# A change to a kernel

A Trainium2 kernel in raw Bass. Each change is traced through the code before it is run; then its result is given, and at the end why.

## The inputs

From the reference program:

~~~python
D_MODEL = 2048
BATCH = 1
SEQ = 256
DEPTH = 1
HEAD_DIM = 64
N_HEADS_SWA = 16
N_KV_SWA = 2
N_HEADS_FOX = 16
WINDOW = 128
BLOCK = 128
D_FF = 5632
CONV_WIDTH = 3
EPS = 1e-6
D_SWA = N_HEADS_SWA * HEAD_DIM
D_KV_SWA = N_KV_SWA * HEAD_DIM
D_FOX = N_HEADS_FOX * HEAD_DIM
D_MIX = D_SWA + D_FOX
D_IN = D_SWA + 2 * D_KV_SWA + 3 * D_FOX + N_HEADS_FOX
CTX_LEN = 256
GRID_W = 64
N_Q_HEADS = D_MODEL // (2 * HEAD_DIM)
N_KV_HEADS = N_Q_HEADS // 4
ATTN_WIDTH = N_Q_HEADS * HEAD_DIM
KV_WIDTH = N_KV_HEADS * HEAD_DIM
POOL_WINDOWS = (2, 4, 8, 16)
POOL_GROUPS = len(POOL_WINDOWS)
POOL_WIDTH = D_MODEL - ATTN_WIDTH
POOL_GROUP_DIM = POOL_WIDTH // POOL_GROUPS
MIX_WIDTH = ATTN_WIDTH + POOL_WIDTH
IN_WIDTH = ATTN_WIDTH + 2 * KV_WIDTH + POOL_WIDTH
D_FF_2 = 4 * D_MODEL
ROPE_BASE = 10000.0
N_MOD = 6
NEG_INF = -1e30
_drawn_inputs = setup_inputs
def setup_inputs(seed=0):
    out = dict(first_inputs(seed))
    for name, value in second_inputs(seed + 1).items():
        if name != "x":
            out[name + "_2"] = value
    return out
def setup_inputs(seed=0):
    import zlib
    import numpy as np
    out = dict(_drawn_inputs(seed))
    spreads = {}
    factors = {'conv_b': 3.515,
     'ctx_2': 6.005,
     'norm_attn_w_2': 8.0,
     'norm_mlp_w_2': 8.0,
     'b_ada_2': 2.928,
     'attn_sink_2': 8.0,
     'pool_scale_2': 4.858,
     'final_norm_w_2': 2.91}
    for name, (base, spread) in spreads.items():
        noise = np.random.default_rng([zlib.crc32(name.encode()), seed]).standard_normal(out[name].shape)
        drawn = base * np.exp(spread * noise) if base else spread * noise
        out[name] = __import__('jax').numpy.asarray(drawn.astype(out[name].dtype))
    for name, factor in factors.items():
        out[name] = (out[name] * factor).astype(out[name].dtype)
    return out
~~~

## The kernel

This version passes the check below. Parts that the changes do not touch are left out, as marked.

~~~python
from contextlib import ExitStack
import numpy as np
import concourse.bass as bass
from concourse import mybir
F32 = mybir.dt.float32
F32R = mybir.dt.float32r
ALU = mybir.AluOpType
ACT = mybir.ActivationFunctionType
AX_X = mybir.AxisListType.X
P = 128
TOK = 256
NB = TOK // P
D = 2048
KT = D // P
DH = 64
# ... lines 16 to 18 left out
CK = N // P
LOADK = 4
STEPK = 2
# ... lines 22 to 35 left out
PG = 256
# ... lines 37 to 49 left out
FIRST_LOAD, FIRST_EVAC = {}, {}
_l = _e = 0
for _name, _n, _per in PHASES:
    FIRST_LOAD[_name], FIRST_EVAC[_name] = _l, _e
# ... lines 54 to 84 left out
        lo, hi = np.clip(q - w // 2, 0, TOK), np.clip(q - w // 2 + w, 0, TOK)
        pool[:, g, :] = ((s >= lo) & (s < hi)) / (hi - lo).astype(np.float32) - (s == q)
    return t, np.ascontiguousarray(pool.reshape(NB, P, len(WINDOWS) * TOK).transpose(1, 0, 2))
def build(nc, a):
    ctx = ExitStack()
# ... lines 90 to 95 left out
    KB_ = 1024
# ... lines 97 to 118 left out
    w_hi = place("w_hi", [P, 4, STEPK, N], "whi", dt=F32R)
    w_lo = place("w_lo", [P, 4, STEPK, N], "wlo", dt=F32R)
    h_both = place("h_both", [P, 2, KT, TOK], "h", dt=F32R)
    h_hi, h_lo = h_both[:, 0], h_both[:, 1]
# ... lines 123 to 135 left out
    conv = place("conv", [P, CK, TOK], "tmp", 4 * KB_)
# ... lines 137 to 170 left out
    ident, qscale = consts[:, 0:P], consts[:, P:P + 8]
    select = nc.alloc_sbuf_tensor_at("select", [P, HEADS], F32R, offset=small_at[0])
    small_at[0] += 64
    gains = small("gains", [P, 88])
    convw = small("convw", [P, 4, CTS])
    bada = small("bada", [P, 96])
    adac = small("adac", [P, 8, KT])
    ada_part = small("ada_part", [P, 2])
    comb = small("comb", [P, KT])
# ... lines 180 to 187 left out
    rstd = small("rstd", [P, 4])
# ... lines 189 to 205 left out
    G = ctx.enter_context(nc.psum_tensor("G", [P, 4, N], F32))
    T = ctx.enter_context(nc.psum_tensor("T", [P, 4, N], F32))
    def sem(name):
        return ctx.enter_context(nc.semaphore(name))
    x_in = [sem(f"x_in{g}") for g in range(4)]
    xt_in = [sem(f"xt_in{q}") for q in range(8)]
    table_in, vec_in, vec2_in, misc_in = sem("table_in"), sem("vec_in"), sem("vec2_in"), sem("misc_in")
    raw_full = [sem(f"raw_full{i}") for i in range(8)]
    hi_ready, lo_ready, step_done = sem("hi_ready"), sem("lo_ready"), sem("step_done")
    bank_evac = sem("bank_evac")
    turned, up_read, low_copied = sem("turned"), sem("up_read"), sem("low_copied")
    base_ready, tap1, gelu_done, conv_used, a_first, a_ready = (
        sem("base_ready"), sem("tap1"), sem("gelu_done"), sem("conv_used"), sem("a_first"), sem("a_ready"))
    silu_e = sem("silu_e")
    ada_full = [sem("ada_full0"), sem("ada_full1")]
    ada_used, ada_biased, cond_in, silu_done, silu_in = (
        sem("ada_used"), sem("ada_biased"), sem("cond_in"), sem("silu_done"), sem("silu_in"))
# ... lines 223 to 228 stand in the diff
        sem("row_full"), sem("x_again"), sem("ctx_in"), sem("tab1_in"), sem("tab2_in"), sem("pool_in"), sem("final_in"))
    y_zero, v_ones, va_ready, vb_ready, v2_ready = (
        sem("y_zero"), sem("v_ones"), sem("va_ready"), sem("vb_ready"), sem("v2_ready"))
    z_ready, e_ready, e1_ready, l_ready, lf_ready, c_done, c_ready = (
        sem("z_ready"), sem("e_ready"), sem("e1_ready"), sem("l_ready"), sem("lf_ready"), sem("c_done"), sem("c_ready"))
    qk_turned, qk_act, qk_dve = sem("qk_turned"), sem("qk_act"), sem("qk_dve")
    s_ready, es_in, masked, es_ready, p_ready, pt_turned, pt_act, pt_dve, pt_used, o_evac = (
        sem("s_ready"), sem("es_in"), sem("masked"), sem("es_ready"), sem("p_ready"), sem("pt_turned"),
        sem("pt_act"), sem("pt_dve"), sem("pt_used"), sem("o_evac"))
    r_ready, r_wide, wide_copied = sem("r_ready"), sem("r_wide"), sem("wide_copied")
    dup_ready, rope_done, pooled_mm, pooled_ev = (
        sem("dup_ready"), sem("rope_done"), sem("pooled_mm"), sem("pooled_ev"))
    g_turned, g_copied, g_stored = sem("g_turned"), sem("g_copied"), sem("g_stored")
    out_ready, out_act, out_stored = sem("out_ready"), sem("out_act"), sem("out_stored")
# ... lines 243 to 245 left out
        return w.rearrange("(t p) n -> p t n", p=P)
    w_in1, w_out1, w_down1 = tiles(a["w_in"][0]), tiles(a["w_out"][0]), tiles(a["w_down"][0])
    w_up1 = a["w_up"][0].rearrange("(t p) (two f) -> p t two f", p=P, two=2)
    w_in2, w_out2 = tiles(a["w_in_2"][0]), tiles(a["w_out_2"][0])
    w_up2, w_down2 = tiles(a["w_mlp_up_2"][0]), tiles(a["w_mlp_down_2"][0])
    w_ada = a["w_ada_turned"].rearrange("(m p) k -> p m k", p=P)
    def tokens(t):
        return t[0].rearrange("(b p) n -> p b n", p=P)
    PRE_MIX, GRP, PRE_FFN, NORM_A, NORM_M, POOL_S = [16 * i for i in range(6)]
# ... lines 255 to 261 stand in the diff
    SQUARED = {"in1": 8, "out1a": 12, "out1b": 16, "y1": 24, "up1": 32, "ctx": 44, "y2": 55, "in2": 56, "up2": 64, "final": 72}
    UNITS = 8
    UCOLS = 2 * P
    def bank(q):
        return T[:, q % 4, :]
    def split_tmp(q):
        return conv[:, 2 * (q % 2):2 * (q % 2) + 2, :].rearrange("p a b -> p (a b)")
    def pair_of(t, q):
        return t[:, 2 * q:2 * q + 2, :].rearrange("p a b -> p (a b)")
    def twice(src, n):
        return src.rearrange("p (g d) -> p g d", d=DH).unsqueeze(2).broadcast_to([P, n, 2, DH])
# ... lines 273 to 278 left out
    def up_set(c):
        return T if c % 2 else G
# ... lines 281 to 286 left out
    def _(sp):
# ... lines 288 to 291 left out
        def load(l, src, d=0):
# ... lines 293 to 350 left out
        for b in range(NB):
            for half in range(2):
                cols = slice(half * 1024, half * 1024 + 1024)
# ... lines 354 to 437 left out
    def _(act):
# ... lines 439 to 441 left out
        def square(src, total, out=junk):
# ... lines 443 to 446 left out
        def squares(g, src, out=junk, sums=sq):
# ... lines 448 to 460 left out
            def scale(q):
                cols = slice(q * UCOLS, q * UCOLS + UCOLS)
                act.activation(dst[:, 0, cols], src[:, 0, cols], ACT.Copy, scale=r(q)).then_inc(xn_act, 1)
            return scale
        def high(name, q, gain, hi, k0=0):
            act.wait_ge(prep_turned, TURNED[name] + q + 1)
            if gain is None:
                ins = act.activation(pair_of(hi, q), bank(q), ACT.Copy)
            else:
                for j in range(2):
                    k = 2 * q + j
                    ins = act.activation(hi[:, k, :], bank(q)[:, TOK * j:TOK * j + TOK], ACT.Copy,
                                         scale=gain[:, k - k0:k - k0 + 1])
            ins.then_inc(prep_hi, 1)
        def high_shifted(name, q, gain, shift, hi):
            act.wait_ge(prep_turned, TURNED[name] + q + 1)
            if q >= 2 or name == "in2":
                act.wait_ge(h_ready, PREP[name] + q - 1)
            for j in range(2):
                k = 2 * q + j
                ins = act.activation(split_tmp(q)[:, TOK * j:TOK * j + TOK], bank(q)[:, TOK * j:TOK * j + TOK], ACT.Identity,
                                     scale=gain[:, k:k + 1], bias=shift[:, k:k + 1])
            ins.then_inc(tmp_act, 1)
            act.wait_ge(tmp_act, SHIFTED[name] + q + 1)
            act.activation(pair_of(hi, q), split_tmp(q), ACT.Copy).then_inc(prep_hi, 1)
        def hi(s, d=0, width=N):
            act.wait_ge(raw_full[s % 8], 32 * (s // 8 + 1) + d * 4)
            if s >= 4:
                act.wait_ge(step_done, s - 3 + d)
            act.activation(w_hi[:, s % 4, :, 0:width], raw[:, s % 8, :, 0:width],
                           ACT.Copy).then_inc(hi_ready, 1)
# ... lines 492 to 510 left out
        s0 = 2 * FIRST_LOAD["in1"]
# ... lines 512 to 532 left out
        s0 = 2 * FIRST_LOAD["in1"]
# ... lines 534 to 580 left out
        def exps1(j):
            for i in range(2):
                n = 2 * j + i
                act.wait_ge(masked, n + 1)
                act.activation(sm1[:, n % 4, 0:P], sm1[:, n % 4, 0:P], ACT.Exp, scale=-1.0,
                               bias=nm[:, j % 4, 2 * i:2 * i + 1])
                act.activation(sm1[:, n % 4, P:3 * P], sm1[:, n % 4, P:3 * P], ACT.Exp, scale=-1.0,
                               bias=nm[:, j % 4, 2 * i + 1:2 * i + 2]).then_inc(p_ready, 1)
# ... lines 589 to 596 left out
        scale = scale_rows(o1, o1, lambda q: rstd[:, q // 4 * NB:q // 4 * NB + 1])
# ... lines 598 to 617 left out
        s0 = 2 * FIRST_LOAD["out1"]
# ... lines 619 to 636 left out
        for c in range(4):
# ... lines 638 to 641 left out
            if c < 3:
                act.wait_ge(step_done, s0 + 8 * c + 8)
                squares(c, lambda b: G[:, 2 * (c % 2) + b, :])
        act.wait_ge(block_done, 1)
        square(G[:, 2, :], sq[:, 0, 3:4])
        block_root("y1", 0)
        act.wait_ge(step_done, s0 + 32)
        square(G[:, 3, :], sq[:, 1, 3:4])
        block_root("y1", 1)
        def new_squares(name):
            def take(g):
# ... lines 653 to 682 stand in the diff
            evac(lambda b: y[:, b, c * N:c * N + N], c % 2, s=s)
        def post1(u, tile, du=0, dt=0):
            def taps():
                act.wait_ge(turned, u + 1 + du)
                if u >= 1:
                    act.wait_ge(conv_used, u + du)
                for j in range(CK):
                    t = (tile + j) if j < 2 else (CT1 + tile + j - 2)
                    ins = act.activation(conv[:, j, :], tt(0)[:, j, :], ACT.Identity,
                                         scale=convw[:, 2, bass.ds(t + dt, 1)], bias=convw[:, 3, bass.ds(t + dt, 1)])
                ins.then_inc(base_ready, 1)
            def gelu():
                act.wait_ge(up_read, u + 1 + du)
                act.activation(conv[:, 0:2, :], conv[:, 0:2, :], ACT.Gelu_apprx_tanh).then_inc(gelu_done, 1)
            return taps, gelu
        def y_squares(c):
            act.wait_ge(bank_evac, FIRST_EVAC["down1c"] + 2 * c + 2)
# ... lines 700 to 734 left out
        for g, n in zip("abc", UPS1):
            s0, u0 = 2 * FIRST_LOAD["up1" + g], UP0["up1" + g]
# ... lines 737 to 769 left out
        scale = scale_rows(x, y, lambda q: rstdx[:, 0:1])
# ... lines 771 to 775 left out
        s0 = 2 * FIRST_LOAD["in2"]
# ... lines 777 to 852 left out
        def exps2(j):
            for i in range(2):
                u = 2 * j + i
                act.wait_ge(masked, 32 + u + 1)
                act.activation(sm2[:, u % 4, :], sm2[:, u % 4, :], ACT.Exp, scale=-1.0,
                               bias=nm[:, j // 2 % 4, 2 * i + j % 2:2 * i + j % 2 + 1],
# ... lines 859 to 879 left out
        for g in range(4):
            act.wait_ge(pooled_mm, g + 1)
            act.activation(pooled[:, 2 * g:2 * g + 2, :], G[:, g, :].rearrange("p (a n) -> p a n", a=2),
                           ACT.Copy).then_inc(pooled_ev, 1)
        s0 = 2 * FIRST_LOAD["out2"]
        for q in range(4, UNITS):
            hi(s0 + q - 1)
            high("out2", q, gains[:, POOL_S:], a_hi, 8)
        for c in range(4):
            if c == 0:
                his(s0 + 7, 4)
            else:
                if c == 3:
                    sqrt_table()
                body(s0 + 8 * c, n=7 if c == 3 else 8)
                new_squares("out2")(c - 1)
        for b in range(NB):
# ... lines 897 to 903 stand in the diff
            def low_parts():
                act.wait_ge(step_done, s + 8 * c + 8 + d)
                act.wait_ge(bank_evac, e + 2 * c + de)
                for part in range(2):
                    act.activation(u_buf[:, part, :].rearrange("p (t n) -> p t n", n=TOK),
                                   up_set(c)[:, 2 * part:2 * part + 2, TOK:2 * TOK], ACT.Copy).then_inc(low_copied, 1)
            def high_part():
                act.wait_ge(up_read, u + c + 1 + du)
                act.activation(a_hi[:, 4 * c:4 * c + 4, :], conv[:], ACT.Copy).then_inc(a_first, 1)
            return low_parts, high_part
        def group2(s, e, u, d=0, de=0, du=0, begun=False, last=False):
            for c in range(4):
                if c == 0 and begun:
# ... lines 917 to 923 left out
        group2(s0, e0, u0, begun=True)
# ... lines 925 to 936 left out
    def _(dve):
        chain = [0]
        def link(ins):
            chain[0] += 1
            ins.then_inc(vchain, 1)
            dve.wait_ge(vchain, chain[0])
        def lo(s, d=0, width=N):
            if s >= STEPS:
                return
            dve.wait_ge(hi_ready, s + 1 + d)
            dve.tensor_tensor(w_lo[:, s % 4, :, 0:width], raw[:, s % 8, :, 0:width],
                              w_hi[:, s % 4, :, 0:width].bitcast(F32), ALU.subtract).then_inc(lo_ready, 1)
# ... lines 949 to 951 left out
        def ada_op(run, k, d=0, dt=0):
# ... lines 953 to 964 left out
            for c in conds:
                col = adac[:, part + 6 * c, at_:at_ + 1] if static else ada_part[:, at_ % 2:at_ % 2 + 1]
                bias = bada[:, part * KT + at_:part * KT + at_ + 1] if static else 0.0
# ... lines 968 to 975 left out
        def root(name, dst, width=D, at=0, parts=slice(0, 4), keep=None, sums=sq, meanwhile=None):
            k = STAT[name]
            cols = slice(at, at + NB)
# ... lines 979 to 991 left out
        def block_recip(name, b, dst):
            dve.wait_ge(root_ready, STAT[name] + b + 1)
            dve.reciprocal(dst[:, b:b + 1], ssq[:, 4 + b:5 + b]).then_inc(rstd_ready, 1)
            dve.wait_ge(rstd_ready, STAT[name] + b + 1)
        def scale_rows(src, dst, r, blocks=(1,)):
            def scale(q, blocks=blocks):
                cols = slice(q * UCOLS, q * UCOLS + UCOLS)
                for b in blocks:
                    ins = dve.tensor_scalar(dst[:, b, cols], src[:, b, cols], r(q, b), None, ALU.mult)
                ins.then_inc(xn_dve, 1)
            return scale
        def low(name, q, gain, hi, lo_out, k0=0):
            dve.wait_ge(prep_hi, PREP[name] + q + 1)
            if gain is None:
                ins = dve.tensor_tensor(pair_of(lo_out, q), bank(q), pair_of(hi, q).bitcast(F32), ALU.subtract)
            else:
                for j in range(2):
                    k = 2 * q + j
                    ins = dve.scalar_tensor_tensor(out=lo_out[:, k, :], in0=bank(q)[:, TOK * j:TOK * j + TOK],
                                                   scalar=gain[:, k - k0:k - k0 + 1], in1=hi[:, k, :].bitcast(F32),
                                                   op0=ALU.mult, op1=ALU.subtract)
            ins.then_inc(h_ready, 1)
        def low_shifted(name, q, hi, lo_out):
            dve.wait_ge(prep_hi, PREP[name] + q + 1)
            dve.tensor_tensor(pair_of(lo_out, q), split_tmp(q), pair_of(hi, q).bitcast(F32), ALU.subtract).then_inc(h_ready, 1)
        dve.memset(ones_col[:], 1.0)
        dve.wait_ge(vec_in, 16)
        s0 = 2 * FIRST_LOAD["in1"]
        def first_low(q):
            dve.wait_ge(prep_hi, PREP["in1"] + q + 1)
            for k in (2 * q, 2 * q + 1):
                ins = dve.scalar_tensor_tensor(out=h_lo[:, k, :], in0=xt[:, k, :], scalar=gains[:, PRE_MIX + k:PRE_MIX + k + 1],
# ... lines 1024 to 1051 left out
        def forget():
            dve.wait_ge(bank_evac, 2 * NARROW + 2)
            for b in range(NB):
                ins = dve.tensor_tensor(ct8[:, b, :], p1[:, b, FB:FB + HEADS], bforget[:], ALU.add)
# ... lines 1056 to 1066 left out
        def forget_rows():
# ... lines 1068 to 1073 left out
            for c0, n in ((0, P), (P, TOK)):
                ins = dve.scalar_tensor_tensor(out=cT[32:48, c0:c0 + n], in0=T[32:48, 3, 0:n], scalar=-1 / SCALE,
# ... lines 1076 to 1137 left out
        scale = scale_rows(o1, o1, lambda q, b: rstd[:, q // 4 * NB + b:q // 4 * NB + b + 1])
# ... lines 1139 to 1162 left out
        s0 = 2 * FIRST_LOAD["out1"]
# ... lines 1164 to 1174 left out
        def weighed(c, b, banks=G):
            dve.tensor_tensor(y[:, b, c * N:c * N + N], banks[:, 2 * (c % 2) + b, :], row[:, c * N:c * N + N],
                              ALU.mult).then_inc(bank_evac, 1)
        tile = 0
        for c in range(4):
# ... lines 1180 to 1186 left out
            if c == 3:
                partial_means("y1")
            if c < 3:
                dve.wait_ge(squared, SQUARED["out1b"] + 2 * c + 2)
                for b in range(NB):
                    weighed(c, b)
        def residual_block(q, b, z=None):
            cols = slice(q * UCOLS, q * UCOLS + UCOLS)
            return dve.scalar_tensor_tensor(out=x[:, b, cols], in0=y[:, b, cols] if z is None else z(b),
                                            scalar=rstd[:, b:b + 1], in1=x[:, b, cols], op0=ALU.mult, op1=ALU.add)
        def residual(q, z=None, blocks=(0, 1)):
# ... lines 1198 to 1240 stand in the diff
            for k in range(k0, n):
                lo(s + 3 + k, d)
                if post and k in (2, 3):
                    post[k - 2]()
                for a, op in zip(at, adas):
                    if a == k:
                        ada_op(*op)
        def post1(u, tile, a_tile, du=0, dt=0):
            def taps():
                dve.wait_ge(base_ready, u + 1 + du)
                for tap in (1, 0):
                    k = 2 - tap
                    for j in range(CK):
                        t = (tile + j) if j < 2 else (CT1 + tile + j - 2)
                        ins = dve.scalar_tensor_tensor(out=conv[:, j, k:TOK], in0=tt(0)[:, j, 0:TOK - k],
                                                       scalar=convw[:, tap, bass.ds(t + dt, 1)], in1=conv[:, j, k:TOK],
# ... lines 1257 to 1275 left out
        def times_row(c):
# ... lines 1277 to 1279 left out
            cols = slice(c * N, c * N + N)
# ... lines 1281 to 1320 left out
        for g, n, run_up, run_down in (("a", 8, 4, 5), ("b", 8, 7, 8), ("c", 6, 9, None)):
            s0, u0 = 2 * FIRST_LOAD["up1" + g], UP0["up1" + g]
            first, each = {"a": (2, 4), "b": (4, 4), "c": (1, 3)}[g]
            begun = {"a": [(3, 0), (3, 1)], "b": [(6, 0), (6, 1)], "c": []}[g]
# ... lines 1325 to 1365 left out
        def y2_root():
# ... lines 1367 to 1372 left out
            for more in (sums[:, NB:2 * NB], xx[:]):
                for b in range(NB):
                    ins = dve.scalar_tensor_tensor(out=sums[:, b:b + 1], in0=sums[:, b:b + 1], scalar=r[:, b:b + 1],
# ... lines 1376 to 1389 left out
        s0 = 2 * FIRST_LOAD["in2"]
# ... lines 1391 to 1445 left out
        def rotate(b, first, heads, done, between):
# ... lines 1447 to 1450 left out
            for s in range(2):
                ins = dve.tensor_tensor(rot5[:, :, :, s, :], qk5[:, :, :, 1 - s, :],
# ... lines 1453 to 1524 left out
        s0 = 2 * FIRST_LOAD["out2"]
# ... lines 1526 to 1528 left out
        for c in range(4):
# ... lines 1530 to 1534 left out
            cols = slice(c * N, c * N + N)
            if c < 3:
                dve.wait_ge(step_done, s0 + 8 * c + 8)
                for b in range(NB):
                    weighed(c, b)
                dve.wait_ge(bank_evac, FIRST_EVAC["out2"] + 2 * c + 2)
                dve.tensor_tensor(x[:, :, cols], x[:, :, cols], y[:, :, cols], ALU.add).then_inc(x_new, 1)
            else:
                combine(comb, NORM_M, 4)
                partial_means("up2")
                for b in range(NB):
                    if b == 0:
                        dve.wait_ge(block_done, 3)
                    else:
                        dve.wait_ge(step_done, s0 + 32)
                    weighed(c, b)
                    dve.wait_ge(bank_evac, FIRST_EVAC["out2"] + 6 + b + 1)
                    dve.tensor_tensor(x[:, b, cols], x[:, b, cols], y[:, b, cols], ALU.add).then_inc(x_new, 1)
        def normed(q, blocks):
            cols = slice(q * UCOLS, q * UCOLS + UCOLS)
# ... lines 1555 to 1566 stand in the diff
                    dve.wait_ge(low_copied, 2 * (u + c - UP0["mlp2"]) + part + 1 + 2 * du)
                    dve.tensor_tensor(conv[:, 2 * part:2 * part + 2, :], up_set(c)[:, 2 * part:2 * part + 2, 0:TOK],
                                      u_buf[:, part, :].rearrange("p (t n) -> p t n", n=TOK), ALU.add).then_inc(bank_evac, 1)
                dve.wait_ge(bank_evac, e + 2 * c + 2 + de)
                dve.scalar_tensor_tensor(out=conv[:], in0=conv[:], scalar=0.0, in1=conv[:],
                                         op0=ALU.max, op1=ALU.mult).then_inc(up_read, 1)
            def low_part():
                dve.wait_ge(a_first, u + c + 1 + du)
                dve.tensor_tensor(a_lo[:, 4 * c:4 * c + 4, :], conv[:], a_hi[:, 4 * c:4 * c + 4, :].bitcast(F32),
                                  ALU.subtract).then_inc(a_ready, 1)
            return squared_relu, low_part
        def group2(s, e, u, d=0, de=0, du=0, first=0, dk=0, dt=0, begun=False, last=False):
            for c in range(4):
                body(s + 8 * c, d, post2(e, u, c - 1, de, du) if c else None,
                     adas=[(ADA_LAST, first + 2 * c + k, dk, dt) for k in range(2)], k0=5 if begun and c == 0 else 0)
            if begun:
                dve.wait_ge(y_zero, 1)
            for c in range(4):
# ... lines 1585 to 1592 left out
                cols = slice(c * N, c * N + N)
# ... lines 1594 to 1602 left out
        def gated(c):
            cols = slice(c * N, c * N + N)
# ... lines 1605 to 1607 left out
            ins = dve.tensor_tensor(x[:, :, cols], x[:, :, cols], y[:, :, cols], ALU.add)
# ... lines 1609 to 1619 left out
        s0, e0, u0 = 2 * FIRST_LOAD["mlp2"], FIRST_EVAC["mlp2"], UP0["mlp2"]
        group2(s0, e0, u0, begun=True)
# ... lines 1622 to 1625 left out
        for b in range(NB):
            cols = slice(3 * N, 4 * N)
# ... lines 1628 to 1641 left out
    def _(pe):
        def step(s, parity, acts, kt, first, last, ready=None, d=0, width=N, banks=G):
# ... lines 1644 to 1647 left out
            for j in range(STEPK):
                wh, wl = w_hi[:, s % 4, j, 0:width], w_lo[:, s % 4, j, 0:width]
                for n, (hi, lo) in enumerate(acts):
                    for b in range(NB):
                        out = banks[:, 2 * (parity if n == 0 else 1) + b, 0:width]
                        ah, al = hi[:, kt + j, b * P:b * P + P], lo[:, kt + j, b * P:b * P + P]
# ... lines 1654 to 1656 left out
                        mm = pe.matmul(out, al, wh, start=False, stop=l)
            mm.then_inc(step_done, 1)
        def up_steps(s, k0, k1, banks, ready, d=0):
            for k in range(k0, k1):
                pe.wait_ge(hi_ready, s + k + 1 + d)
                pe.wait_ge(*ready(k))
                for j in range(STEPK):
                    kt = STEPK * k + j
                    for t in range(CK):
                        pe.matmul(banks[:, t, :].rearrange("p (a n) -> p a n", n=TOK), w_hi[:, (s + k) % 4, j, P * t:P * t + P],
                                  h_both[:, :, kt, :], start=kt == 0, stop=False)
                pe.wait_ge(lo_ready, s + k + 1 + d)
                for j in range(STEPK):
                    kt = STEPK * k + j
                    for t in range(CK):
                        mm = pe.matmul(banks[:, t, 0:TOK], w_lo[:, (s + k) % 4, j, P * t:P * t + P], h_hi[:, kt, :],
                                       start=False, stop=kt == KT - 1)
                mm.then_inc(step_done, 1)
# ... lines 1675 to 1677 left out
        def steps(s, k0, k1, parity, acts, ready, e=None, d=0, de=0, per=8, width=N):
            if k0 == 0 and e is not None and not (isinstance(e, int) and e <= 0):
                pe.wait_ge(bank_evac, e + de)
            for k in range(k0, k1):
                step(s + k, parity, acts, STEPK * k, k == 0, k == per - 1, ready(k), d, width)
        def prepped(name):
            return lambda k: (h_ready, PREP[name] + k + 1)
        H, A = [(h_hi, h_lo)], [(a_hi, a_lo)]
        def turn(name, src, q):
            if name in NORMED:
                if name != "up2":
                    pe.wait_ge(xn_act, NORMED[name] + q + 1)
                pe.wait_ge(xn_dve, NORMED[name] + q + 1)
            if name == "up1":
                pe.wait_ge(x_new, X_NEW[name] + q + 1)
            if q >= 4:
                pe.wait_ge(h_ready, PREP[name] + q - 3)
            for j in range(2):
                for b in range(NB):
                    mm = pe.transpose(bank(q)[:, TOK * j + b * P:TOK * j + b * P + P],
                                      src[:, b, (2 * q + j) * P:(2 * q + j + 1) * P], ident)
            mm.then_inc(prep_turned, 1)
# ... lines 1700 to 1713 stand in the diff
                    if b == 0:
                        pe.wait_ge(hi_ready, s + k + 1)
                        pe.wait_ge(lo_ready, s + k + 1)
                        pe.wait_ge(*ready(kt // STEPK + k))
                    for j in range(STEPK):
                        wh, wl = w_hi[:, (s + k) % 4, j, :], w_lo[:, (s + k) % 4, j, :]
                        hi, lo = acts
                        ah, al = (t[:, kt + STEPK * k + j, b * P:b * P + P] for t in (hi, lo))
                        last = k == n - 1 and j == STEPK - 1
                        pe.matmul(banks[:, 2 + b, :], ah, wh, start=False, stop=False)
                        pe.matmul(banks[:, 2 + b, :], ah, wl, start=False, stop=False)
                        mm = pe.matmul(banks[:, 2 + b, :], al, wh, start=False, stop=last)
                    if b == 1:
                        mm.then_inc(step_done, 1)
                if b == 0:
                    mm.then_inc(block_done, 1)
        def keep_busy(n, bank_=2):
            for _ in range(n):
                pe.transpose(G[:, bank_, 0:P], ident, ident)
        pe.wait_ge(table_in, 16)
        keep_busy(16)
        s0, r = 2 * FIRST_LOAD["in1"], prepped("in1")
# ... lines 1736 to 1738 left out
        def turn1_qk(g):
# ... lines 1740 to 1744 left out
            for j, col in enumerate(QK[4 * g:4 * g + 4]):
                for b in range(NB):
                    src = p1[:, b, col:col + P] if col >= 0 else dup1[:, b, -1 - col].rearrange("p a d -> p (a d)")
                    mm = pe.transpose(tt(g % 2)[:, j, b * P:b * P + P], src, ident)
# ... lines 1749 to 1756 left out
        def scores1(j):
# ... lines 1758 to 1767 left out
            for blk, (c0, w) in enumerate(((0, P), (P, 2 * P))):
                for i in range(2):
# ... lines 1770 to 1772 left out
                    rows = slice(DH * i, DH * i + DH)
                    mm = pe.matmul(G[:, (n + 2) % 4, c0:c0 + w], qk1(q)[rows, 0, P * blk:P * blk + P], qk1(k)[rows, 0, 0:w],
# ... lines 1775 to 1788 left out
        def turn_p(n, src, width):
            pe.wait_ge(p_ready, n + 1)
            for c in range(width // P):
                mm = pe.transpose(T[:, n % 2, P * c:P * c + P], src[:, P * c:P * c + P], ident)
# ... lines 1793 to 1830 left out
        s0, e0, r = 2 * FIRST_LOAD["out1"], FIRST_EVAC["out1"], prepped("out1")
# ... lines 1832 to 1841 left out
        def turn_up(u, e, d=0, du=0, de=0):
            pe.wait_ge(bank_evac, e + de)
            if u >= 1:
                pe.wait_ge(up_read, u + du)
            for j in range(CK):
                for b in range(NB):
                    mm = pe.transpose(tt(0)[:, j, b * P:b * P + P], u_buf[:, b, P * j:P * j + P], ident)
            mm.then_inc(turned, 1)
        for g, n in zip("abc", UPS1):
            s0, e0, u0, r = 2 * FIRST_LOAD["up1" + g], FIRST_EVAC["up1" + g], UP0["up1" + g], prepped("up1")
            sd, ed = 2 * FIRST_LOAD["down1" + g], FIRST_EVAC["down1" + g]
            per = 8 if n == 8 else 6
            def ready(k, u0=u0):
                return a_ready, u0 + k + 1
            def up_pair(s, e, u, d, de, du, tail=False, begun=2):
                for c in range(2):
                    steps(s + 8 * c, 2 if c else begun, 8, c, H, r, d=d)
                    if tail and c == 1:
                        steps(sd, 0, 2, 0, A, ready, ed - 2, per=per)
                    else:
                        steps(s + 8 * c + 8, 0, 2, 1 - c, H, r, e + 2 * c, d, de)
# ... lines 1863 to 1871 stand in the diff
            with pe.Fori(0, n // 2 - 2) as i:
                up_pair(s0 + 16, e0 + 4, u0 + 2, i * 16, i * 4, i * 2)
            up_pair(s0 + 8 * n - 16, e0 + 2 * n - 4, u0 + n - 2, 0, 0, 0, tail=True)
            for c in range(3 if n == 6 else 4):
                steps(sd + per * c, 2 if c == 0 else 0, per, c % 2, A, ready, ed + 2 * (c - 1), per=per)
                if c == 1 and g == "c":
                    pe.wait_ge(ada_used, ADA_BASE[ADA_LAST])
                    pe.transpose(T[0:KT, 3, 0:P], adac[:, 2, :], ident).then_inc(g_turned, 1)
        s0, e0, r = 2 * FIRST_LOAD["in2"], FIRST_EVAC["in2"], prepped("in2")
        def down_step(k):
            steps(s0 - 6, k, k + 1, 1, A, ready, e0 - 4, per=6)
        def ctx_step(k):
            steps(s0, k, k + 1, 0, H, prepped("ctx"), e0 - 2)
        def in2_step(k):
            steps(s0 + 8, k, k + 1, 1, A, r, e0)
        turn("ctx", cx, 0)
# ... lines 1888 to 1926 left out
        def turn_qk(g):
# ... lines 1928 to 1930 left out
            for j in range(4):
                for b in range(NB):
                    out = tt((7 + g) % 2)[:, j, b * P:b * P + P]
                    if g < 2:
                        src = p2[:, b, Q2 + P * (4 * g + j):Q2 + P * (4 * g + j + 1)]
                    else:
                        kv = 2 * (g - 2) + j // 2
                        src = dup2[:, NB * (j % 2) + b, kv].rearrange("p a d -> p (a d)")
                    mm = pe.transpose(out, src, ident)
# ... lines 1940 to 1953 left out
        def scores2(j):
# ... lines 1955 to 1959 left out
            for i in range(2):
                rows = slice(DH * i, DH * i + DH)
                mm = pe.matmul(G[:, (2 * j + i) % 4, :], q2t[rows, t, P * blk:P * blk + P], k2t[rows, t // 2, :],
# ... lines 1963 to 1970 left out
        def pv2(j):
# ... lines 1972 to 1975 left out
            for c in range(4):
                for i in range(2):
                    mm = pe.matmul(T[DH * i:DH * i + DH, 2 + t % 2, P * blk:P * blk + P], vx2[:, c, t // 2, :],
# ... lines 1979 to 1981 left out
            if blk:
                pe.wait_ge(r_ready, t + 1)
                for k in range(2):
                    for i in range(2):
                        mm = pe.matmul(T[DH * i:DH * i + DH, 2 + t % 2, TOK + P * k:TOK + P * k + P],
# ... lines 1987 to 1999 left out
        for g in range(4):
            for c in range(2):
                for b in range(NB):
                    q0 = b * (P - max(WINDOWS) // 2)
                    mm = pe.matmul(G[:, g, TOK * c + q0:TOK * c + TOK], p2[:, b, U2 + PG * g + P * c:U2 + PG * g + P * c + P],
# ... lines 2005 to 2008 left out
        def mix(q):
            g = q - 4
            for dt in range(2):
                for c in range(2):
                    mm = pe.matmul(bank(q)[:, TOK * dt:TOK * dt + TOK], pool_w[:, g, c, P * dt:P * dt + P], pooled[:, 2 * g + c, :],
                                   start=c == 0, stop=c == 1)
            mm.then_inc(prep_turned, 1)
        s0, e0, r = 2 * FIRST_LOAD["out2"], FIRST_EVAC["out2"], prepped("out2")
# ... lines 2017 to 2025 left out
        s0, e0, u0, r = 2 * FIRST_LOAD["mlp2"], FIRST_EVAC["mlp2"], UP0["mlp2"], prepped("up2")
        def group2(s, e, u, d=0, de=0, du=0, begun=0, last=False):
            def ready(k):
                return a_ready, u + k // 2 + 1 + du
            for c in range(4):
                if begun == 0 or c:
                    pe.wait_ge(bank_evac, e + (-4, 0, 2, 4)[c] + de)
                up_steps(s + 8 * c, 0 if c else begun, 8, up_set(c), r, d)
            for c in range(4):
                pe.wait_ge(bank_evac, e + (6, 6, 8, 8)[c] + de)
                first = s + 32 + 8 * c
                if last and c == 0:
                    pe.wait_ge(ada_used, ADA_END[ADA_RUNS[ADA_LAST][0]])
                    pe.transpose(G[0:KT, 3, 0:P], adac[:, 5, :], ident).then_inc(g_turned, 1)
                    down_steps(first, 0, 8, c, ready)
                elif last and c == 1:
                    pe.wait_ge(g_copied, 2)
                    down_steps(first, 0, 8, c, ready)
                elif last and c == 3:
                    down_steps(first, 0, 4, c, ready)
                    last_steps(first + 4, A[0], 8, ready, 4, down_set(c))
# ... lines 2047 to 2054 stand in the diff
        group2(s0 + 64 * (GROUPS2 - 1), e0 + 16 * (GROUPS2 - 1), u0 + 4 * (GROUPS2 - 1), last=True)
    ctx.close()
NAMES = ["x", "c_2", "c_ctx_2", "w_in", "b_forget", "sinks", "w_out", "post_mix_g", "w_up", "w_down", "post_ffn_g", "ctx_2",
         "w_in_2", "attn_sink_2", "pool_w_2", "w_out_2", "w_mlp_up_2", "w_mlp_down_2", "final_norm_w_2"]
VECTORS = ["pre_mix_g", "grp_swa_g", "grp_fox_g", "pre_ffn_g", "norm_attn_w_2", "norm_mlp_w_2", "pool_scale_2",
           "conv_w", "conv_b", "b_ada_2"]
def kernel(**inputs):
    import concourse.bacc as bacc
    from concourse.bass_utils import run_bass_kernel_spmd
# ... lines 2064 to 2066 left out
    w_ada_turned = np.asarray(inputs["w_ada_2"])[0].T
    vectors = [np.asarray(inputs[n]).reshape(-1, P) for n in VECTORS]
    columns = np.concatenate(vectors, axis=0).T
    x_turned = np.asarray(inputs["x"])[0].T.reshape(KT, P, TOK).transpose(1, 0, 2).reshape(P, KT * TOK)
# ... lines 2071 to 2079 left out
~~~

## The check

Each version is built for the chip and then run in the instruction-level simulator with its race detector on. The run must end, and the outputs must be finite and agree with the reference within bounds. A version can fail by a data race, a semaphore race, a deadlock, NaN or inf, wrong values, a read of memory that it has not written, or a refusal by the build. The simulator fills memory that was never written with NaN and refuses most reads of bytes that still belong to an earlier tile.

## Change 1, to the kernel above

~~~diff
--- before.py
+++ after.py
@@ -223,6 +223,7 @@
     squared, mean_ready, root_ready, rstd_ready = sem("squared"), sem("mean_ready"), sem("root_ready"), sem("rstd_ready")
     xn_act, xn_dve, prep_turned, tmp_act, tmp_dve, prep_hi, h_ready = (
         sem("xn_act"), sem("xn_dve"), sem("prep_turned"), sem("tmp_act"), sem("tmp_dve"), sem("prep_hi"), sem("h_ready"))
+    half_rows, half_turned, half_hi, half_ready = sem("half_rows"), sem("half_turned"), sem("half_hi"), sem("half_ready")
     x_new, crossed, block_done = sem("x_new"), sem("crossed"), sem("block_done")
     vchain = sem("vchain")
     row_full, x_again, ctx_in, tab1_in, tab2_in, pool_in, final_in = (
@@ -255,7 +256,7 @@
     PREP = {"in1": 0, "out1": 8, "up1": 16, "ctx": 24, "in2": 32, "out2": 40, "up2": 48}
     TURNED = {"out1": 0, "up1": 8, "ctx": 16, "in2": 24, "out2": 28, "up2": 36}
     NORMED = {"out1": 0, "ctx": 8, "in2": 16, "up2": 24}
-    SHIFTED = {"ctx": 0, "in2": 8, "up2": 16}
+    SHIFTED = {"ctx": 0, "in2": 8, "up2": 15}
     X_NEW = {"up1": 0, "in2": 8, "out2": 16, "final": 21}
     STAT = {"in1": 0, "out1a": 1, "out1b": 2, "y1": 3, "up1": 5, "ctx": 6, "y2": 7, "in2": 8, "up2": 9, "final": 11}
     MEAN = {"in1": 0, "out1a": 1, "out1b": 2, "y1": 3, "up1": 4, "ctx": 5, "y2": 6, "in2": 7, "up2": 8, "final": 9}
@@ -653,30 +654,24 @@
                 act.wait_ge(x_new, X_NEW[name] + g + 1 if name != "up1" else X_NEW[name] + 2 * g + 2)
                 squares(g, lambda b: x[:, b, g * N:g * N + N])
             return take
-        def begin(s, high, scale=lambda q: None):
-            scale(0)
-            scale(1)
-            high(0)
-            scale(2)
-            high(1)
-            scale(3)
-            high(2)
-            scale(4)
-            hi(s + 2)
-            scale(5)
-            high(3)
-            high(4)
-            scale(6)
-            scale(7)
-            hi(s + 3)
-            high(5)
-            hi(s + 4)
-            high(6)
-            hi(s + 5)
-            high(7)
-            hi(s + 6)
-            hi(s + 7)
-        begin(2 * FIRST_LOAD["up1a"], lambda q: high("up1", q, gains[:, PRE_FFN:], h_hi))
+        def up1_high_half(q, b):
+            for k in (2 * q, 2 * q + 1):
+                ins = act.activation(h_hi[:, k, b * P:b * P + P], T[:, b, P * k:P * k + P], ACT.Copy,
+                                     scale=gains[:, PRE_FFN + k:PRE_FFN + k + 1])
+            return ins
+        def up1_high(q):
+            high("up1", q, gains[:, PRE_FFN:], h_hi)
+        s0 = 2 * FIRST_LOAD["up1a"]
+        act.wait_ge(half_turned, 1)
+        up1_high_half(1, 0).then_inc(half_hi, 1)
+        act.wait_ge(prep_turned, TURNED["up1"] + 2)
+        up1_high_half(0, 1).then_inc(prep_hi, 1)
+        up1_high_half(1, 1).then_inc(prep_hi, 1)
+        hi(s0 + 2)
+        for q in range(2, 7):
+            up1_high(q)
+            hi(s0 + q + 1)
+        up1_high(7)
         def up_evac(c, e, d, func):
             evac(lambda b: u_buf[:, b, :], c % 2, func, s=e, d=d, scaled=func == ACT.Copy)
         def first_down(c, s):
@@ -897,7 +892,31 @@
             act.wait_ge(x_new, X_NEW["out2"] + 3 + b + 1)
             square(x[:, b, 3 * N:4 * N], sq[:, b, 3:4])
             block_root("up2", b)
-        begin(2 * FIRST_LOAD["mlp2"], lambda q: high_shifted("up2", q, comb, adac[:, 3, :], h_hi))
+        def up2_high(q):
+            high_shifted("up2", q, comb, adac[:, 3, :], h_hi)
+        def up2_high_half(b):
+            for k in range(2):
+                ins = act.activation(h_hi[:, k, b * P:b * P + P], bank(3 * b)[:, P * k:P * k + P], ACT.Identity,
+                                     scale=comb[:, k:k + 1], bias=adac[:, 3, k:k + 1])
+            return ins
+        s0 = 2 * FIRST_LOAD["mlp2"]
+        act.wait_ge(half_turned, 2)
+        up2_high_half(0).then_inc(half_hi, 1)
+        act.wait_ge(prep_turned, TURNED["up2"] + 1)
+        up2_high_half(1).then_inc(prep_hi, 1)
+        up2_high(1)
+        hi(s0 + 2)
+        up2_high(2)
+        up2_high(3)
+        hi(s0 + 3)
+        up2_high(4)
+        up2_high(5)
+        hi(s0 + 4)
+        up2_high(6)
+        hi(s0 + 5)
+        up2_high(7)
+        hi(s0 + 6)
+        hi(s0 + 7)
         s0, u0 = 2 * FIRST_LOAD["mlp2"], UP0["mlp2"]
         e0 = FIRST_EVAC["mlp2"]
         def post2(s, e, u, c, d, de, du):
@@ -1198,43 +1217,50 @@
             for b in blocks:
                 ins = residual_block(q, b, z)
             ins.then_inc(x_new, 1)
-        def first_rows(q):
-            residual(q, blocks=(1,) if q < 3 else (0, 1))
-            if q == 2:
-                weighed(3, 1)
-                dve.wait_ge(bank_evac, FIRST_EVAC["up1a"])
+        def up1_low_half(q, b):
+            for k in (2 * q, 2 * q + 1):
+                ins = dve.scalar_tensor_tensor(out=h_lo[:, k, b * P:b * P + P], in0=T[:, b, P * k:P * k + P],
+                                               scalar=gains[:, PRE_FFN + k:PRE_FFN + k + 1],
+                                               in1=h_hi[:, k, b * P:b * P + P].bitcast(F32), op0=ALU.mult, op1=ALU.subtract)
+            return ins
+        def up1_low(q):
+            low("up1", q, gains[:, PRE_FFN:], h_hi, h_lo)
         dve.wait_ge(squared, SQUARED["y1"] - 1)
         weighed(3, 0)
         dve.wait_ge(x_again, 16)
         block_recip("y1", 0, rstd)
         dve.wait_ge(bank_evac, FIRST_EVAC["up1a"] - 2)
+        residual_block(0, 0)
+        residual_block(1, 0).then_inc(half_rows, 1)
+        residual_block(2, 0)
+        dve.wait_ge(half_turned, 1)
+        for k in range(2):
+            ins = dve.tensor_scalar(h_hi[:, k, 0:P], T[:, 0, P * k:P * k + P], gains[:, PRE_FFN + k:PRE_FFN + k + 1], None, ALU.mult)
+        link(ins)
+        up1_low_half(0, 0).then_inc(half_ready, 1)
+        block_recip("y1", 1, rstd)
         for q in range(3):
-            residual_block(q, 0)
-        block_recip("y1", 1, rstd)
-        def begin(s, rows, low):
-            rows(0)
-            rows(1)
-            rows(2)
-            low(0)
-            rows(3)
-            low(1)
-            rows(4)
-            low(2)
-            rows(5)
-            lo(s + 2)
-            rows(6)
-            low(3)
-            rows(7)
-            low(4)
-            lo(s + 3)
-            low(5)
-            lo(s + 4)
-            low(6)
-            lo(s + 5)
-            low(7)
-            lo(s + 6)
-            lo(s + 7)
-        begin(2 * FIRST_LOAD["up1a"], first_rows, lambda q: low("up1", q, gains[:, PRE_FFN:], h_hi, h_lo))
+            residual(q, blocks=(1,))
+        dve.wait_ge(half_hi, 1)
+        up1_low_half(1, 0).then_inc(half_ready, 1)
+        for q in range(2):
+            dve.wait_ge(prep_hi, PREP["up1"] + q + 1)
+            up1_low_half(q, 1).then_inc(h_ready, 1)
+        s0 = 2 * FIRST_LOAD["up1a"]
+        lo(s0 + 2)
+        residual(3)
+        up1_low(2)
+        residual(4)
+        up1_low(3)
+        lo(s0 + 3)
+        weighed(3, 1)
+        dve.wait_ge(bank_evac, FIRST_EVAC["up1a"])
+        for q in range(5, 8):
+            residual(q)
+            up1_low(q - 1)
+            lo(s0 + q - 1)
+        up1_low(7)
+        lo(s0 + 7)
         TILE_AT = {1: (4,), 2: (1, 5), 3: (1, 4, 6), 4: (1, 3, 5, 7), 6: (0, 1, 3, 4, 6, 7)}
         def body(s, d=0, post=None, n=8, adas=(), k0=0):
             at = {0: (), 2: (5, 6), 4: (5, 5, 6, 7)}[len(adas)] if k0 else TILE_AT.get(len(adas), ())
@@ -1555,12 +1581,53 @@
             for b in blocks:
                 ins = dve.tensor_scalar(y[:, b, cols], x[:, b, cols], rstdx[:, b:b + 1], None, ALU.mult)
             return ins
+        def up2_rows(q):
+            normed(q, (1,) if q < 3 else (0, 1)).then_inc(xn_dve, 1)
+        def up2_low(q):
+            low_shifted("up2", q, h_hi, h_lo)
+        def up2_half(b):
+            for k in range(2):
+                ins = dve.tensor_scalar(conv[:, k, b * P:b * P + P], bank(3 * b)[:, P * k:P * k + P], comb[:, k:k + 1],
+                                        adac[:, 3, k:k + 1], ALU.mult, ALU.add)
+            link(ins)
+        def up2_low_half(b):
+            cols = slice(b * P, b * P + P)
+            return dve.tensor_tensor(h_lo[:, 0:2, cols], conv[:, 0:2, cols], h_hi[:, 0:2, cols].bitcast(F32), ALU.subtract)
+        s0 = 2 * FIRST_LOAD["mlp2"]
         block_recip("up2", 0, rstdx)
-        for q in range(3):
-            normed(q, (0,))
+        normed(0, (0,)).then_inc(half_rows, 1)
+        normed(1, (0,))
+        normed(2, (0,))
         block_recip("up2", 1, rstdx)
-        begin(2 * FIRST_LOAD["mlp2"], lambda q: normed(q, (1,) if q < 3 else (0, 1)).then_inc(xn_dve, 1),
-              lambda q: low_shifted("up2", q, h_hi, h_lo))
+        up2_rows(0)
+        dve.wait_ge(half_turned, 2)
+        up2_half(0)
+        dve.wait_ge(half_hi, 2)
+        up2_low_half(0)
+        up2_rows(1)
+        dve.wait_ge(prep_turned, TURNED["up2"] + 1)
+        up2_half(1)
+        dve.wait_ge(prep_hi, PREP["up2"] + 1)
+        up2_low_half(1).then_inc(h_ready, 1)
+        up2_rows(2)
+        up2_rows(3)
+        up2_low(1)
+        lo(s0 + 2)
+        up2_rows(4)
+        up2_low(2)
+        up2_rows(5)
+        up2_low(3)
+        lo(s0 + 3)
+        up2_rows(6)
+        up2_low(4)
+        up2_rows(7)
+        up2_low(5)
+        lo(s0 + 4)
+        up2_low(6)
+        lo(s0 + 5)
+        up2_low(7)
+        lo(s0 + 6)
+        lo(s0 + 7)
         def post2(e, u, c, de, du):
             def squared_relu():
                 for part in range(2):
@@ -1700,14 +1767,18 @@
         def turns(name, src, first=0, last=UNITS):
             for q in range(first, last):
                 turn(name, src, q)
-        def begin(name, src, first_steps):
-            turns(name, src, 0, 3)
-            first_steps(0)
-            turns(name, src, 3, 5)
-            first_steps(1)
-            turns(name, src, 5, 7)
-            first_steps(2)
-            turns(name, src, 7, 8)
+        def turn_block(src, b, kts, bank_):
+            for n, kt in enumerate(kts):
+                mm = pe.transpose(bank(bank_)[:, P * n:P * n + P], src[:, b, kt * P:kt * P + P], ident)
+            return mm
+        def half_step(s, k, b):
+            for j in range(STEPK):
+                wh, wl = w_hi[:, (s + k) % 4, j, :], w_lo[:, (s + k) % 4, j, :]
+                ah, al = (t[:, STEPK * k + j, b * P:b * P + P] for t in (h_hi, h_lo))
+                pe.matmul(G[:, b, :], ah, wh, start=k == 0 and j == 0, stop=False)
+                pe.matmul(G[:, b, :], ah, wl, start=False, stop=False)
+                mm = pe.matmul(G[:, b, :], al, wh, start=False, stop=False)
+            return mm
         def last_steps(s, acts, kt, ready, n=2, banks=G):
             for b in range(NB):
                 for k in range(n):
@@ -1863,9 +1934,27 @@
                     turn_up(u + c, e + 2 * c + 2, d, du, de)
             if g == "a":
                 pe.wait_ge(bank_evac, e0 - 2)
-                keep_busy(16, 0)
-                begin("up1", x, lambda k: steps(s0, k, k + 1, 0, H, r))
-                up_pair(s0, e0, u0, 0, 0, 0, begun=3)
+                keep_busy(2, 0)
+                pe.wait_ge(half_rows, 1)
+                turn_block(x, 0, range(4), 0).then_inc(half_turned, 1)
+                keep_busy(8, 0)
+                pe.wait_ge(hi_ready, s0 + 2)
+                pe.wait_ge(lo_ready, s0 + 2)
+                pe.wait_ge(half_ready, 1)
+                half_step(s0, 0, 0)
+                pe.wait_ge(x_new, X_NEW["up1"] + 2)
+                turn_block(x, 1, range(4), 1).then_inc(prep_turned, 2)
+                pe.wait_ge(half_ready, 2)
+                half_step(s0, 1, 0)
+                turn("up1", x, 2)
+                pe.wait_ge(h_ready, PREP["up1"] + 1)
+                half_step(s0, 0, 1).then_inc(step_done, 1)
+                pe.wait_ge(h_ready, PREP["up1"] + 2)
+                half_step(s0, 1, 1).then_inc(step_done, 1)
+                for k in range(2, 7):
+                    turn("up1", x, k + 1)
+                    steps(s0, k, k + 1, 0, H, r)
+                up_pair(s0, e0, u0, 0, 0, 0, begun=7)
             else:
                 steps(s0, 0, 2, 0, H, r, e0 - 2)
                 up_pair(s0, e0, u0, 0, 0, 0)
@@ -2047,8 +2136,16 @@
                 else:
                     down_steps(first, 0, 8, c, ready, d)
         pe.wait_ge(bank_evac, e0)
-        keep_busy(27, 0)
-        begin("up2", y, lambda k: up_steps(s0, k, k + 1, up_set(0), r))
+        keep_busy(9, 0)
+        pe.wait_ge(half_rows, 2)
+        turn_block(y, 0, range(2), 0).then_inc(half_turned, 1)
+        keep_busy(8, 0)
+        pe.wait_ge(xn_dve, NORMED["up2"] + 1)
+        turn_block(y, 1, range(2), 3).then_inc(prep_turned, 1)
+        turn("up2", y, 1)
+        for k in range(3):
+            up_steps(s0, k, k + 1, up_set(0), r)
+            turns("up2", y, 2 * k + 2, 2 * k + 4)
         group2(s0, e0, u0, begun=3)
         with pe.Fori(0, GROUPS2 - 2) as g:
             group2(s0 + 64, e0 + 16, u0 + 4, g * 64, g * 16, g * 4)
~~~

### Trace

1. The diff, hunk by hunk.
- Four new semaphores: `half_rows`, `half_turned`, `half_hi`, `half_ready`.
- `SHIFTED["up2"]` goes from 16 to 15 (`tmp_act`).
- ACT up1: `begin` is replaced by half-block copies from `T` banks 0 and 1 into `h_hi`; the last two `hi` calls go.
- ACT up2: `up2_high_half` reads `bank(0)` and `bank(3)` and writes `h_hi[:, 0:2]`.
- DVE up1: DVE writes `h_hi[:, 0:2, 0:P]` itself, `up1_low_half` writes `h_lo`, and `weighed(3, 1)` moves later.
- DVE up2: `up2_half` writes `conv[:, 0:2]`, and `up2_low_half` writes `h_lo`.
- PE helpers `turn_block` and `half_step` (`G` banks 0, 1) replace `begin`.
- PE up1 runs steps 0 to 6 early, `begun=7`.
- PE up2 uses `T` banks 0 and 3, then `turn`s 1 to 7.

2. Do the counts meet the constants?
- `prep_turned` up1: 2 from `turn_block`, plus turns 2 to 7, gives 8, so 8 to 16 as `TURNED["ctx"]` says. No wait on 9 remains.
- `prep_hi`, `h_ready` up1: 2 halves plus q = 2..7, 8 each.
- `x_new` up1: 3 + 1 + 1 + 3 = 8.
- `step_done` up1 chunk 0: 2 + 5 + one step from `begun=7` = 8.
- up2: `prep_turned` 1 + 7, `prep_hi` 1 + 7, `h_ready` 1 + 7, `xn_dve` 8.
- `tmp_act`: 16 before up2; q = 0 no longer increments, so q = 1 brings 17 and waits 15 + 1 + 1 = 17; q = 7 brings 23 and waits 23. The constant 15 fits.

3. Are `hi(s0 + 7)` and `lo(s0 + 7)` still issued? ACT: `hi(s0 + 2)`, then q = 2..6 gives s0+3..s0+7. DVE: s0+2, s0+3, the loop gives s0+4..s0+6, then s0+7. All six are present on each engine.

4. Does moving `weighed(3, 1)` starve a residual? It writes `y[:, 1, 1536:2048]`, read by `residual(6)` and `residual(7)`; `residual(3)` and `residual(4)` cover columns 768:1280. The wait on `bank_evac` at `FIRST_EVAC["up1a"]` follows it and precedes q = 5. It reads `G` bank 3, while PE steps 0 to 7 of parity 0 write banks 0 and 1. In `up_pair`, c = 0 then starts parity 1 with `steps(s + 8, 0, 2, 1, H, r, e + 0)`, which waits `bank_evac >= e0`. That wait protects bank 3.

5. PSUM banks in up1. `T` bank 0: PE writes 512 columns and increments `half_turned` to 1. DVE, after `dve.wait_ge(half_turned, 1)`, reads `T[:, 0, 0:256]` in two `tensor_scalar` and again in `up1_low_half(0, 0)`. ACT, after `act.wait_ge(half_turned, 1)`, reads `T[:, 0, 256:512]` in `up1_high_half(1, 0)`. Both engines are released by the same increment. Does anything order them? ACT waits on nothing from DVE here; DVE waits `half_hi >= 1` only later, before `up1_low_half(1, 0)`. The Trainium skill, "PSUM — Partial Sum Buffer", states that two engines on one bank and quadrant at once collide, reads against reads and disjoint columns included. Both read all 128 partitions of bank 0. The two reads are unordered on one bank: a bank conflict.

6. The same pattern on `T` bank 1. ACT issues `up1_high_half(0, 1)` (columns 0:256, `prep_hi` to 17), then `up1_high_half(1, 1)` (columns 256:512). DVE waits `prep_hi >= 17` and runs `up1_low_half(0, 1)`, reading `T[:, 1, 0:256]` while ACT may still read 256:512 of that bank. In the passing `high` and `low`, DVE read `bank(q)` only after `prep_hi` reported ACT's whole read of it. That exclusion is lost here.

7. Reuse of banks 0 and 1 by PE. `turn("up1", x, 4)` writes bank 0 after `h_ready >= 17`. That increment sits on `up1_low_half(0, 1)`; the last DVE read of bank 0, `up1_low_half(1, 0)`, increments `half_ready` to 2, which PE awaited before `half_step(s0, 1, 0)`. ACT's read is behind `half_hi`, which that DVE instruction awaited. Turn 5 writes bank 1 after `h_ready >= 18`, carried by the last reader. Both reuses are covered.

8. DVE read-after-write on `x` and `h_hi`. `residual_block(0, 0)` and `(1, 0)` feed PE through `half_rows` on the second. `h_hi[:, 0:2, 0:P]` is written by DVE and read by `up1_low_half(0, 0)` after `link(ins)`. `residual_block(2, 0)` has no increment of its own; turn 2 waits `x_new >= 3` on a later DVE instruction, as the earlier code arranged. The SBUF hand-offs are linked.

9. Accumulation flags in `half_step`. `keep_busy(8, 0)` writes `G` bank 0 before `half_step(s0, 0, 0)`, whose first matmul has `start=True`. Bank 1 gets its start at `half_step(s0, 0, 1)`. Each group has its own bank, and steps 2 to 7 continue without start. Transposes in between go to `T`. The sums are sound.

10. PSUM in up2. `turn_block(y, 0, range(2), 0)` writes `T[:, 0, 0:256]` and brings `half_turned` to 2. ACT `up2_high_half(0)` reads those columns after `act.wait_ge(half_turned, 2)`; DVE `up2_half(0)` reads the same columns after `dve.wait_ge(half_turned, 2)`, and waits `half_hi >= 2` only afterwards. For bank 3, ACT and DVE both wait `prep_turned >= 37` and both read `T[:, 3, 0:256]`; DVE's `prep_hi` wait comes after `up2_half(1)`. Two more read-read pairs on one bank with no order between the engines.

11. Bank 3 rewritten by `turn("up2", y, 3)`. It has no `h_ready` wait (q < 4), but it follows `up_steps(s0, 0, 1)`, which waits `h_ready >= 49`. That increment is on `up2_low_half(1)`, behind `link` of `up2_half(1)` and `prep_hi >= 49`. Both readers of bank 3 are done. Turn 4 into bank 0 waits the same value.

12. `conv` in up2. DVE writes `conv[:, 0:2]`, which is `split_tmp(0)`. ACT writes `split_tmp(1)` at q = 1, and `split_tmp(2)`, the same bytes as `split_tmp(0)`, after `h_ready >= 48 + 2 - 1 = 49`. That wait covers the DVE reads of `conv`.

13. Is there a wait cycle? up1: `hi(s0 + 4)` needs `step_done >= s0 + 1`, given by `half_step(s0, 0, 1)` after `h_ready >= 17`. `up1_high(7)` needs turn 7, issued at k = 6 before step 6, needing `x_new >= 8` and `h_ready >= 20`; DVE reaches `residual(7)` after `lo(s0 + 5)`, needing `hi(s0 + 5)` and `step_done >= s0 + 2`, long given. up2: `hi(s0 + 4)` needs step 0; `up2_high(6)` needs turn 6, after step 2, needing `lo(s0 + 2)` and `h_ready >= 51`, which DVE reaches after `up2_low(2)`. Every wait can be met.

14. Operands. DVE and ACT read PSUM with one PSUM tensor input each. DVE already writes F32R into `h_lo`, and the new write into `h_hi` has the same dtype. Four more semaphores: the full total cannot be formed from the printed lines. No space grows.

15. Weighing. Counts, values and progress hold. What remains are the unordered ACT and DVE accesses to one PSUM bank. The first is in up1: ACT's `up1_high_half(1, 0)` against DVE's `tensor_scalar` on `T` bank 0, both released by `half_turned >= 1`, with no semaphore between them on any schedule. Bank 1 in up1 and banks 0 and 3 in up2 follow. The forecast is a data race by PSUM bank conflict on `T` bank 0; a pass would require the detector to ignore read-read pairs on a bank.

Verdict before the run: it fails with a data race (chance of passing: 36 in 100).

### Result

The version failed with a data race.

~~~text
PsumBankConflict: PSUM bank conflict (core 0): Activation READ(T) and the earlier DVE READ(T) both use PSUM bank 4, partitions 0-31, and nothing orders them: the earlier instruction is DVE instruction #568 and engine Activation is only synchronized with DVE instructions through #565.
Prior Instruction I-6810 : DVE TensorScalarPtr out=[dt.float32r@h_both_52_set+256:[[8192, 128], [1, 128]]] in=[dt.float32@T_set+128:[[2048, 128], [1, 128]], dt.float32@gains_100_set+33:[[88, 128], [1, 1]]] op0=AluOpType.mult reverse0=False op1=AluOpType.bypass reverse1=False apply_transpose=False is_tensor_scalar_addr=False is_scalar_tensor_tensor=False is_tensor_tensor_scan=False negate_second_output=False  update:S[vchain]++1
Current Instruction I-3210 : ACT Activation wait:S[half_turned]>=1 out=[dt.float32r@h_both_52_set+512:[[8192, 128], [1, 128]]] in=[dt.float32@T_set+256:[[2048, 128], [1, 128]], 0, dt.float32@gains_100_set+34:[[88, 128], [1, 1]], 0] func=ActivationFunctionType.Copy 
~~~

## Trying a fix

Step 5 found it: PSUM bank 4 is `T` bank 0, DVE #568 the `tensor_scalar` with k = 1 (`T`+128), the Activation `up1_high_half(1, 0)` at `T`+256. Steps 6 and 10 name the same slip on three more banks. Each pair of readers needs one semaphore order.

~~~diff
--- before.py
+++ after.py
@@ -663,5 +663,5 @@
             high("up1", q, gains[:, PRE_FFN:], h_hi)
         s0 = 2 * FIRST_LOAD["up1a"]
-        act.wait_ge(half_turned, 1)
+        act.wait_ge(half_ready, 1)
         up1_high_half(1, 0).then_inc(half_hi, 1)
         act.wait_ge(prep_turned, TURNED["up1"] + 2)
@@ -1245,5 +1245,5 @@
         up1_low_half(1, 0).then_inc(half_ready, 1)
         for q in range(2):
-            dve.wait_ge(prep_hi, PREP["up1"] + q + 1)
+            dve.wait_ge(prep_hi, PREP["up1"] + 2)
             up1_low_half(q, 1).then_inc(h_ready, 1)
         s0 = 2 * FIRST_LOAD["up1a"]
@@ -1601,12 +1601,10 @@
         block_recip("up2", 1, rstdx)
         up2_rows(0)
-        dve.wait_ge(half_turned, 2)
+        dve.wait_ge(half_hi, 2)
         up2_half(0)
-        dve.wait_ge(half_hi, 2)
         up2_low_half(0)
         up2_rows(1)
-        dve.wait_ge(prep_turned, TURNED["up2"] + 1)
+        dve.wait_ge(prep_hi, PREP["up2"] + 1)
         up2_half(1)
-        dve.wait_ge(prep_hi, PREP["up2"] + 1)
         up2_low_half(1).then_inc(h_ready, 1)
         up2_rows(2)
~~~

`half_ready` reaches 1 on DVE's last read of `T` bank 0 columns 0:256, before ACT reads; `half_hi` orders DVE's next read. On the other three banks DVE follows ACT's whole read. The dropped turn waits hold through the other engine. No count or space changes, and no new wait closes a cycle. A fault hidden behind the first in left-out lines is the remaining risk. Chance of passing: 86 in 100.

The patched version passed the check.

The passing run confirms that ordering the readers clears the report. It cures the fault, giving up the overlap of ACT and DVE on these tiles. The edits for `T` bank 1 and for up2 were not tested alone, and the patched version was not run on a chip. "three more banks" should read three more pairs, and "the other three banks" the other three pairs: bank 1, then banks 0 and 3 in up2. With ACT's wait left at `half_turned`, a DVE wait for `half_hi >= 1` before the first `tensor_scalar` would also order the up1 pair on `T` bank 0 (not run).

## Why change 1 failed

The rule is from the Trainium skill, "PSUM — Partial Sum Buffer": two engines must not use one bank and quadrant together, even for two reads at disjoint columns. In the earlier kernel `low` read `bank(q)` only after `prep_hi` reported ACT's whole read. A run on a chip would be harmed when the reads overlap: that page reports an error status and wrong read data (not run).

The trace in hindsight. Step 5 decided it. Step 1 is false where it says that the last two `hi` calls go: the new ACT loop issues `hi(s0 + 6)` and `hi(s0 + 7)` at q = 5 and 6, as step 3 counts. Step 14 left the semaphore total open; the build accepted it. The detector does report read-read pairs, the doubt in step 15. No run reported the conflicts of steps 6 and 10: the first run stopped before them, and the patched version orders those reads as well. Step 2's 16 before up2 rested on `SHIFTED`.

To carry over. When two engines work on one PSUM tile, as ScalarE and VectorE do here, check that each has its own bank or its own 32-partition quadrants, or that a semaphore orders their accesses; unordered accesses to disjoint columns of one bank and quadrant still conflict, two reads included.
